# Moving the rounding of the PEER gate weights from the Vector engine to the Scalar engine and reordering the main expert loop around it

A Trainium2 kernel in raw Bass, reviewed for correctness before it was run.

## The reference

~~~python
import math
import jax, jax.numpy as jnp
from jax import lax
import numpy as np
D_MODEL = 1024
BATCH = 1
SEQ = 512
DEPTH = 1
CHUNK = 64
D_MIX = D_MODEL
D_POOL = D_MIX // 2
D_LRU = D_MIX - D_POOL
POOL_WINDOWS = (2, 4, 8, 16)
POOL_GROUPS = len(POOL_WINDOWS)
POOL_GW = D_POOL // POOL_GROUPS
LRU_HEADS = 8
LRU_HD = D_LRU // LRU_HEADS
CONV_W = 4
LRU_C = 8.0
PEER_HEADS = 8
PEER_NKEYS = 128
PEER_N = PEER_NKEYS * PEER_NKEYS
PEER_DKEY = 256
PEER_TOPK = 16
PEER_BLOCK = 128
LN_EPS = 1e-5
ALPHA = (2.0 * DEPTH) ** 0.25
BETA = (8.0 * DEPTH) ** -0.25
kernel_name = "hybrid_pool_rglru_peer_deepnorm_adaln"
def layer_norm(x, g, b):
    xf = x.astype(jnp.float32)
    mu = jnp.mean(xf, axis=-1, keepdims=True)
    var = jnp.mean(jnp.square(xf - mu), axis=-1, keepdims=True)
    y = (xf - mu) * lax.rsqrt(var + LN_EPS)
    return (y * g.astype(jnp.float32) + b.astype(jnp.float32)).astype(x.dtype)
def pool_mixer(p, w_grp, scale):
    B, S, _ = p.shape
    pf = p.astype(jnp.float32).reshape(B, S, POOL_GROUPS, POOL_GW)
    cs = jnp.cumsum(pf, axis=1)
    count = jnp.arange(1, S + 1, dtype=jnp.float32)
    outs = []
    for g, w in enumerate(POOL_WINDOWS):
        cg = cs[:, :, g]
        lag = jnp.pad(cg[:, :S - w], ((0, 0), (w, 0), (0, 0)))
        mean = (cg - lag) / jnp.minimum(count, float(w))[None, :, None]
        outs.append(mean - pf[:, :, g])
    y = jnp.stack(outs, axis=2).astype(p.dtype)
    y = jnp.einsum('bsgi,gij->bsgj', y, w_grp).reshape(B, S, D_POOL)
    return y * scale
def _lin_rec_combine(left, right):
    a1, b1 = left
    a2, b2 = right
    return a1 * a2, a2 * b1 + b2
def rglru_mixer(xr, yg, conv_w, conv_b, wa, ba, wx, bx, lam):
    B, S, _ = xr.shape
    xc = lax.conv_general_dilated(xr, conv_w, window_strides=(1,), padding=((CONV_W - 1, 0),),
                                  dimension_numbers=('NWC', 'WIO', 'NWC'),
                                  feature_group_count=D_LRU) + conv_b
    xh = xc.reshape(B, S, LRU_HEADS, LRU_HD)
    r = jax.nn.sigmoid(jnp.einsum('bshi,hij->bshj', xh, wa) + ba).reshape(B, S, D_LRU)
    i = jax.nn.sigmoid(jnp.einsum('bshi,hij->bshj', xh, wx) + bx).reshape(B, S, D_LRU)
    log_a = -LRU_C * jax.nn.softplus(-lam.astype(jnp.float32)) * r.astype(jnp.float32)
    a = jnp.exp(log_a)
    b = jnp.sqrt(-jnp.expm1(2.0 * log_a)) * (i * xc).astype(jnp.float32)
    _, h = lax.associative_scan(_lin_rec_combine, (a, b), axis=1)
    return h.astype(xr.dtype) * jax.nn.gelu(yg)
def peer(h, w_q, k1, k2, u, v):
    B, S, D = h.shape
    T = B * S
    half = PEER_DKEY // 2
    hf = h.reshape(T, D)
    q = (hf @ w_q).reshape(T, PEER_HEADS, PEER_DKEY).astype(jnp.float32)
    q = (q - jnp.mean(q, -1, keepdims=True)) * lax.rsqrt(jnp.var(q, -1, keepdims=True) + LN_EPS)
    s1 = jnp.einsum('thd,nd->thn', q[..., :half], k1.astype(jnp.float32))
    s2 = jnp.einsum('thd,nd->thn', q[..., half:], k2.astype(jnp.float32))
    v1, i1 = lax.top_k(s1, PEER_TOPK)
    v2, i2 = lax.top_k(s2, PEER_TOPK)
    cand = (v1[..., :, None] + v2[..., None, :]).reshape(T, PEER_HEADS, PEER_TOPK * PEER_TOPK)
    vs, j = lax.top_k(cand, PEER_TOPK)
    e = (jnp.take_along_axis(i1, j // PEER_TOPK, axis=-1) * PEER_NKEYS
         + jnp.take_along_axis(i2, j % PEER_TOPK, axis=-1))
    g = jax.nn.softmax(vs, axis=-1).astype(h.dtype)
    nb = T // PEER_BLOCK
    hk = PEER_HEADS * PEER_TOPK
    xb_all = hf.reshape(nb, PEER_BLOCK, D)
    eb_all = e.reshape(nb, PEER_BLOCK, hk)
    gb_all = g.reshape(nb, PEER_BLOCK, hk)
    def block(args):
        xb, eb, gb = args
        act = jax.nn.gelu(jnp.einsum('td,tkd->tk', xb, u[eb]))
        return jnp.einsum('tk,tkd->td', gb * act, v[eb])
    out = lax.map(block, (xb_all, eb_all, gb_all))
    return out.reshape(B, S, D)
def setup_inputs(seed: int = 0) -> dict:
    key = jax.random.key(seed)
    ks = jax.random.split(key, 32)
    f32 = jnp.float32
    D = D_MODEL
    L = DEPTH
    def nrm(k, shape, s):
        return jax.random.normal(k, shape, f32) * s
    gate_slots = jnp.repeat(jnp.array([0.0, 0.0, 1.0, 0.0, 0.0, 1.0], f32), D)
    a_c = jax.random.uniform(ks[15], (L, D_LRU), f32, 0.9, 0.999)
    a0 = a_c ** (1.0 / LRU_C)
    return {
        "x": nrm(ks[0], (BATCH, SEQ, D), 1.0),
        "c": nrm(ks[1], (BATCH, D), 1.0),
        "ln0_g": 1.0 + nrm(ks[2], (D,), 0.02),
        "ln0_b": nrm(ks[3], (D,), 0.02),
        "ada_w": nrm(ks[4], (L, D, 6 * D), 0.2 * D ** -0.5),
        "ada_b": gate_slots + nrm(ks[5], (L, 6 * D), 0.02),
        "w_in": nrm(ks[6], (L, D, D_POOL + 2 * D_LRU), D ** -0.5),
        "pool_w": nrm(ks[7], (L, POOL_GROUPS, POOL_GW, POOL_GW), POOL_GW ** -0.5),
        "pool_scale": 1.0 + nrm(ks[8], (L, D_POOL), 0.02),
        "conv_w": nrm(ks[9], (L, CONV_W, 1, D_LRU), CONV_W ** -0.5),
        "conv_b": nrm(ks[10], (L, D_LRU), 0.02),
        "lru_wa": nrm(ks[11], (L, LRU_HEADS, LRU_HD, LRU_HD), LRU_HD ** -0.5),
        "lru_ba": nrm(ks[12], (L, LRU_HEADS, LRU_HD), 0.02),
        "lru_wx": nrm(ks[13], (L, LRU_HEADS, LRU_HD, LRU_HD), LRU_HD ** -0.5),
        "lru_bx": nrm(ks[14], (L, LRU_HEADS, LRU_HD), 0.02),
        "lru_lambda": jnp.log(a0) - jnp.log1p(-a0),
        "w_out": nrm(ks[16], (L, D_MIX, D), BETA * D_MIX ** -0.5),
        "ln1_g": 1.0 + nrm(ks[17], (L, D), 0.02),
        "ln1_b": nrm(ks[18], (L, D), 0.02),
        "peer_wq": nrm(ks[19], (L, D, PEER_HEADS * PEER_DKEY), D ** -0.5),
        "peer_k1": nrm(ks[20], (L, PEER_NKEYS, PEER_DKEY // 2), (PEER_DKEY // 2) ** -0.5),
        "peer_k2": nrm(ks[21], (L, PEER_NKEYS, PEER_DKEY // 2), (PEER_DKEY // 2) ** -0.5),
        "peer_u": nrm(ks[22], (L, PEER_N, D), D ** -0.5),
        "peer_v": nrm(ks[23], (L, PEER_N, D), BETA),
        "ln2_g": 1.0 + nrm(ks[24], (L, D), 0.02),
        "ln2_b": nrm(ks[25], (L, D), 0.02),
    }
def reference(x, c, ln0_g, ln0_b, ada_w, ada_b, w_in, pool_w, pool_scale, conv_w, conv_b,
              lru_wa, lru_ba, lru_wx, lru_bx, lru_lambda, w_out, ln1_g, ln1_b,
              peer_wq, peer_k1, peer_k2, peer_u, peer_v, ln2_g, ln2_b):
    x = layer_norm(x, ln0_g, ln0_b)
    cond = jax.nn.silu(c)
    for l in range(DEPTH):
        mod = cond @ ada_w[l] + ada_b[l]
        sh1, sc1, g1, sh2, sc2, g2 = [m[:, None, :] for m in jnp.split(mod, 6, axis=-1)]
        h = x * (1.0 + sc1) + sh1
        z = h @ w_in[l]
        zp = z[..., :D_POOL]
        zx = z[..., D_POOL:D_POOL + D_LRU]
        zg = z[..., D_POOL + D_LRU:]
        y_pool = pool_mixer(zp, pool_w[l], pool_scale[l])
        y_lru = rglru_mixer(zx, zg, conv_w[l], conv_b[l], lru_wa[l], lru_ba[l],
                            lru_wx[l], lru_bx[l], lru_lambda[l])
        y = jnp.concatenate([y_pool, y_lru], axis=-1) @ w_out[l]
        x = layer_norm(ALPHA * x + g1 * y, ln1_g[l], ln1_b[l])
        h = x * (1.0 + sc2) + sh2
        y = peer(h, peer_wq[l], peer_k1[l], peer_k2[l], peer_u[l], peer_v[l])
        x = layer_norm(ALPHA * x + g2 * y, ln2_g[l], ln2_b[l])
    return x
_drawn_inputs = setup_inputs
def setup_inputs(seed=0):
    import zlib
    import numpy as np
    out = dict(_drawn_inputs(seed))
    spreads = {}
    factors = {'lru_ba': 19.445, 'lru_bx': 5.725, 'ln2_g': 8.167, 'ln2_b': 8.021, 'pool_scale': 2.791}
    for name, (base, spread) in spreads.items():
        noise = np.random.default_rng([zlib.crc32(name.encode()), seed]).standard_normal(out[name].shape)
        drawn = base * np.exp(spread * noise) if base else spread * noise
        out[name] = __import__('jax').numpy.asarray(drawn.astype(out[name].dtype))
    for name, factor in factors.items():
        out[name] = (out[name] * factor).astype(out[name].dtype)
    return out
~~~

## The kernel before

This version passed the check below.

Parts that the change does not touch are left out, as marked.

~~~python
from contextlib import ExitStack
import concourse.bass as bass
from concourse import mybir
from concourse.alu_op_type import AluOpType as ALU
F32 = mybir.dt.float32
F32R = mybir.dt.float32r
F16 = mybir.dt.float16
U32 = mybir.dt.uint32
ACT = mybir.ActivationFunctionType
AX = mybir.AxisListType
P = 128
D = 1024
KD = D // P
S = 512
TB = S // P
NMOD = 6
WINDOWS = (2, 4, 8, 16)
NG = len(WINDOWS)
CONV_W = 4
H = 8
DK = 256
NK = 128
K = 16
PICKS = H * K
CHUNK_C = 512
PIECES = ([("ada", j) for j in range(4)] + [("win", 1), ("ada", 4), ("ada", 5), ("win", 0), ("ada", 6), ("ada", 7)]
          + [("win", 2), ("ada", 8), ("ada", 9), ("wout", 0), ("wout", 1), ("ada", 10)]
          + [("wq", 0), ("ada", 11), ("wq", 1), ("wq", 2), ("wq", 3)])
GATE_PIECES = (4, 5, 10, 11)
SLOTS = 4
SLOT_OF = [n % SLOTS for n in range(len(PIECES) - 5)] + [0, 3, 1, 2, 3]
CAND_A = 4 * K
CAND = CAND_A + (K - 4) * 4
LN_EPS = 1e-5
ALPHA = 2.0 ** 0.25
LRU_C = 8.0
DROPPED = -3.0e38
PAD_P = max(WINDOWS)
PAD_C = 4
NT = NK
GT = 2
RT = 2 * GT
OUTS = 2 * TB
NGROUP = NT // GT
LAST = NGROUP - GT
TOK = 2
PAIRS = 4
BATCH = PAIRS * TOK
BUFS = 4
STAGE_T = 64
NST = S // STAGE_T
T_TURN, T_RANK, T_SCATTER, T_STORE = 26, 28, 4 * TB, 20
T_EARLY = T_RANK + T_SCATTER + T_STORE
GATE_UP = 2.0 ** 15
COLS = {}
# ... lines 56 to 61 left out
NCOLS = _n
ROWS = ("ln0_g", "ln0_b", "ln1_g", "ln1_b", "ln2_g", "ln2_b", "gate1_b", "gate2_b")
FIN_POOL = 3
BANKS_X = (2, 3, 4, 5)
BANKS_H = (4, 5, 0, 1)
NZ = 12
Y_BANKS = 6
BANKS_RANK = (7, 1)
BANKS_SCATTER = (7, 6)
AT_SCORES = (6, 12)
AT_EXP = 24
C_ID, C_IOTA, C_ONE, C_MEAN, C_EPS, C_CNT = 0, P, 2 * P, 3 * P, 3 * P + 1, 3 * P + 2
NCONST = C_CNT + NG * PAD_P
class Chain:
    def __init__(self, eng, sem, reg=None, per=0):
        self.eng, self.sem, self.reg, self.per, self.n = eng, sem, reg, per, 0
    def link(self, ins):
        ins.then_inc(self.sem, 1)
        self.n += 1
        self.eng.wait_ge(self.sem, self.n if self.reg is None else self.reg * self.per + self.n)
def build(nc, x, cols, rows, consts, ada_w, w_in, w_out, wq, pool_w, wa, wx, k1t, k2t, ut, v, out):
    ctx = ExitStack()
    with ctx:
        def sb(name, shape, dt=F32):
            return ctx.enter_context(nc.sbuf_tensor(name, shape, dt))
        def sem(name):
            return ctx.enter_context(nc.semaphore(name))
        gates = nc.dram_tensor("gates_dram", [NT // 2, P, NST, 2 * STAGE_T], F32, kind="Internal").ap()
        early = nc.dram_tensor("early_dram", [T_EARLY, P, S], F32, kind="Internal").ap()
        bank = [ctx.enter_context(nc.psum_tensor(f"bank{i}", [P, 512], F32)) for i in range(8)]
# ... lines 92 to 109 left out
        ARENA = 23552
        wbuf = before.enter_context(nc.sbuf_tensor("wbuf", [P, SLOTS * KD * CHUNK_C], F32))
        arena = before.enter_context(nc.sbuf_tensor("arena", [P, ARENA], F32))
# ... lines 113 to 129 left out
        inv_count = cst[:, C_CNT:C_CNT + NG * PAD_P].rearrange("p (g w) -> p g w", g=NG)
        def vec(name, j=None):
            a, b = COLS[name]
            return col[:, a:b] if j is None else col[:, a + j:a + j + 1]
# ... lines 134 to 155 left out
        AFTER_Z = (8192 + 5120)
# ... lines 157 to 247 left out
        def _(sp):
            for tb in range(TB):
                sp.dma_start(xt[:, tb, :], x[tb * P:(tb + 1) * P, :]).then_inc(s_x[tb], 16)
            for n, (name, j) in enumerate(PIECES):
                slot = SLOT_OF[n]
                if (name, j) in (("win", 0), ("wq", 3)):
                    sp.wait_ge(s_hlo, KD if name == "win" else 2 * KD)
                if slot in SLOT_OF[:n]:
                    sp.wait_ge(*used_up(max(m for m in range(n) if SLOT_OF[m] == slot)))
# ... lines 257 to 303 left out
            def load_group(i, r):
                g = i * RT + r
                if not isinstance(i, int) or T_EARLY + GT + 1 + g + RT < NT:
                    load_u(i, T_EARLY + GT + 1 + r)
                for j in range(GT):
                    s = (GT * (r + 1) + j) % RT
                    tile = i * (GT * RT) + (GT * (r + 1) + j)
                    if not isinstance(i, int) or tile + RT < NT:
                        sp.wait_ge(s_vlo, tile + 1)
                        sp.dma_start(v_raw[:, s:s + 1, :], v[bass.ds(tile + RT, 1)].rearrange("a p n -> p a n")
                                     ).then_inc(s_v[s], 16)
                s, pair = (r + 1) % RT, i * RT + (r + 1)
                if not isinstance(i, int) or pair + RT < NGROUP:
                    sp.wait_ge(s_w, i * (GT * RT) + (GT * (r + 1) + 1))
                    sp.dma_start(early_in[:, s:s + 1, :], early[bass.ds(pair + RT, 1)].rearrange("a p n -> p a n")
                                 ).then_inc(s_early[s], 16)
                if not isinstance(i, int) or pair + 2 < NGROUP:
                    sp.wait_ge(s_w, i * (GT * RT) + (GT * (r + 1) + 2))
                    sp.dma_start(gate_in[:, s % 2:s % 2 + 1].rearrange("p a b j t -> p a (b j t)"),
                                 gates[bass.ds(pair + 2, 1)].rearrange("a p b n -> p a (b n)")
                                 ).then_inc(s_g[s % 2], 16)
            for s in range(GT):
                sp.wait_ge(s_vlo, s + 1)
                sp.dma_start(v_raw[:, s, :], v[RT + s]).then_inc(s_v[s], 16)
            sp.wait_ge(s_w, 1)
            sp.dma_start(early_in[:, 0, :], early[RT]).then_inc(s_early[0], 16)
            sp.wait_ge(s_w, GT)
            sp.dma_start(gate_in[:, 0], gates[2].rearrange("p b (j t) -> p b j t", j=2)).then_inc(s_g[0], 16)
            for r in range(RT):
# ... lines 333 to 343 left out
        def _(pool):
# ... lines 345 to 359 left out
            def affine(nth, n):
# ... lines 361 to 364 left out
                if n < TB:
                    pool.tensor_tensor(xt[:, tb, :], xt[:, tb, :], row_g[:, :], ALU.mult).then_inc(s_x0mul, 1)
                else:
                    pool.wait_ge(s_x0mul, TB * nth + tb + 1)
                    pool.tensor_tensor(xt[:, tb, :], xt[:, tb, :], row_b[:, :], ALU.add).then_inc(s_x0, 1)
# ... lines 370 to 429 left out
            for n in range(T_EARLY - T_STORE - 1, T_EARLY):
# ... lines 431 to 433 left out
                split_u(0, GT + n)
            with pool.Fori(0, NT // RT - 1) as i:
                for c in range(GT, GT + RT):
                    split_v(c % RT, i * RT + c)
            for n in range(NT - GT, NT):
                split_v(n % RT, n)
            pool.wait_ge(s_rows, 96)
# ... lines 441 to 446 left out
        def _(act):
# ... lines 448 to 464 left out
            def hi_weights(n):
                if n < NZ:
                    wait_piece(act, "win", win_order[n // 4])
                    if n >= 2:
                        act.wait_ge(s_zmm, n - 1)
                else:
                    m = n - NZ
                    act.wait_ge(s_centre, m // 2 + 1)
                    if m >= 2:
                        act.wait_ge(s_qmm, m - 1)
                act.activation(u_hi[:, n % 2], weights(n), ACT.Copy).then_inc(s_wthi, 1)
            root_of_variance(0)
            hi_weights(0)
# ... lines 478 to 480 left out
            for n in range(12):
                dst = (zx[:, n % 4, PAD_C:], zp[:, n % 4, PAD_P:], zg[:, n % 4, :])[n // 4]
                act.wait_ge(s_zmm, n + 1)
                act.activation(dst, bank[n % 2][:, :], ACT.Copy).then_inc(s_zev, 1)
                if n + 2 < NZ:
                    hi_weights(n + 2)
# ... lines 487 to 493 left out
            for g in range(NG):
                act.wait_ge(s_poolmm, g + 1)
                act.activation(yT[:, g, :], bank[(6, 0)[g % 2]][:, :], ACT.Copy, scale=vec("pool_scale", g)
                               ).then_inc(s_poolev, 1)
            act.wait_ge(s_decay, 1)
# ... lines 499 to 507 left out
            root_of_variance(1)
            def queries(i, par, h, first):
                if not first:
                    act.wait_ge(s_smm, h - 1)
                for half in range(2):
                    act.wait_ge(s_qmm, h * 2 + (half + 1))
                    act.activation(qT[:, par, half, :], bank[half][:, :], ACT.Copy)
                    act.activation(sq[:, par, half, :], bank[half][:, :], ACT.Square).then_inc(s_qev, 1)
                    if h + 1 < H:
# ... lines 517 to 520 left out
            modulate(1, BANKS_H, scale2, bias2)
            def scores(par, h, first):
                act.wait_ge(s_smm, h + 1)
                if not first:
                    act.wait_ge(s_routed, h - 1)
                for b in range(2):
                    act.activation(s_all[:, par, 2 * b:2 * b + 2, :],
                                   bank[(2, 5)[par] + b][:, :].rearrange("p (t n) -> p t n", t=2), ACT.Copy
                                   ).then_inc(s_sev, 1)
            def hi_u(i, c):
                act.wait_ge(s_u[c % RT], i * 16 + 16 * (c // RT + 1))
                if c >= GT or not isinstance(i, int):
                    act.wait_ge(s_amm, i * RT + (c - (GT - 1)))
                act.activation(u_hi[:, c % GT], u_raw[:, c % RT], ACT.Copy).then_inc(s_uhi, 1)
            def early_gelu(i, c, banks):
                act.wait_ge(s_amm, i * RT + (c + 1))
                if c >= GT or not isinstance(i, int):
                    act.wait_ge(s_spill[c % GT], i * 32 + 16 * (c // GT))
                act.activation(gelu_out[:, c % GT, :], bank[banks[c % GT]][:, :], ACT.Gelu_apprx_tanh
# ... lines 540 to 547 left out
            for h in range(2, H):
                queries(0, h % 2, h, False)
                behind = 1 if h < H // 2 else 2
                if h not in (H // 2, H - 1):
                    scores((h - behind) % 2, h - behind, h - behind < 2)
            hi_u(0, 0)
# ... lines 554 to 564 left out
            for n, (dst, scale) in enumerate(((i1T, 1.0), (i2T, 1.0), (wT[:, 0:S // 2], GATE_UP),
                                              (wT[:, S // 2:], GATE_UP))):
                act.wait_ge(s_scmm, n + 1)
                src_at = slice(0, S) if n < 2 else slice((n - 2) * S // 2, (n - 1) * S // 2)
                made = bank[n][:, src_at]
                if n < 2:
                    made = made.rearrange("p (b t) -> p b t", t=BATCH)
                act.activation(dst, made, ACT.Copy, scale=scale).then_inc(s_scev, 1)
            for n in range(T_TURN, T_RANK):
                early_gelu(0, n, BANKS_SCATTER)
            with act.Fori(0, TB) as i:
                for s in range(RT):
                    b = s // 2
                    if s % 2 == 0:
                        act.wait_ge(s_stage[b], i * 16 + 16)
                    for q in range(8):
                        act.wait_ge(s_scmm, i * (P // 4) + (4 + s * 8 + q + 1))
                        at = (s % 2) * 32 + 4 * q
                        dst = stage[b][:, :, at:at + 4].rearrange("p i t -> p t i")
                        act.activation(dst, bank[q % 4][:, :].rearrange("p (t i) -> p t i", t=4), ACT.Copy,
                                       scale=1.0 / GATE_UP).then_inc(s_scev, 1)
                    early_gelu(i, T_RANK + s, BANKS_SCATTER)
            def hi_v(s, landed, free):
                act.wait_ge(s_v[s], landed)
                if free is not None:
                    act.wait_ge(s_vmm, free)
                act.activation(v_hi[:, s, :], v_raw[:, s, :], ACT.Copy).then_inc(s_vhi, 1)
            for n in range(T_STORE):
                early_gelu(0, T_RANK + T_SCATTER + n, BANKS_SCATTER)
                if n == T_STORE - 3:
                    act.wait_ge(s_stage[1], 16 * (TB + 1))
                    for j in range(GT):
                        hi_v(j, 16, None)
            def gelu(i, c, stored, used):
                act.wait_ge(s_amm, i * RT + (c + 1))
                if stored:
                    act.wait_ge(s_spill[c % GT], 16 * T_EARLY // GT)
                else:
                    act.wait_ge(s_w, used)
                act.activation(gelu_out[:, c % GT, :], bank[c % RT][:, :], ACT.Gelu_apprx_tanh).then_inc(s_act, 1)
            def group(i, r):
                g = i * RT + r
                for j in range(GT):
                    n = GT * (r + 1) + j
                    first = isinstance(i, int) and g == 0
                    hi_v(n % RT, i * (16 * GT) + 16 * (n // RT + 1), None if first else i * (RT * OUTS) + r * OUTS)
                gelu(i, T_EARLY + 1 + r, isinstance(i, int) and g == 0, i * (GT * RT) + GT * r)
                if not isinstance(i, int) or T_EARLY + GT + 1 + g < NT:
                    hi_u(i, T_EARLY + GT + 1 + r)
            gelu(0, T_EARLY, True, 0)
            hi_u(0, T_EARLY + GT)
            for r in range(RT):
                group(0, r)
            with act.Fori(1, NGROUP // RT - 2) as i:
                for r in range(RT):
                    group(i, r)
            for g in range(NGROUP - 2 * RT, LAST + 1):
                group(g // RT, g % RT)
            for tb in range(TB):
                act.wait_ge(s_ff, tb + 1)
                act.activation(sd[:, tb:tb + 1], mv[:, tb, 1:2], ACT.Sqrt, bias=eps).then_inc(s_fsd, 1)
                act.wait_ge(s_frs, tb + 1)
                act.activation(xt[:, tb, :], xt[:, tb, :], ACT.Identity, bias=nmean[:, tb:tb + 1],
                               scale=rstd[:, tb:tb + 1]).then_inc(s_fnorm, 1)
        @block.tensor
        def _(pe):
            def modulation(j):
                n = ada_order.index(j)
                pe.wait_ge(s_part, n + 1)
                if j in GATE_PIECES:
                    mm = pe.matmul(bank[(6, 3)[j % 2]][:, :], ones, part[:, n % 2, :], start=True, stop=True)
                else:
                    for m in range(4):
                        mm = pe.matmul(bank[7][:, 4 * j + m:4 * j + m + 1], part[:, n % 2, m * P:(m + 1) * P],
                                       ones[:, 0:1], start=True, stop=True)
                mm.then_inc(s_modmm, 1)
            def transposes(nth, banks, chunks=range(KD)):
                pe.wait_ge(s_ln, TB * (nth + 1))
                for k in chunks:
                    if k >= len(banks):
                        pe.wait_ge(s_h, KD * nth + k - len(banks) + 1)
                    for tb in range(TB):
                        mm = pe.transpose(bank[banks[k % len(banks)]][:, tb * P:(tb + 1) * P],
                                          xt[:, tb, k * P:(k + 1) * P], ident)
                    mm.then_inc(s_tr, 1)
            def thrice(out, k, n, pairs):
                (a_hi, a_lo), (b_hi, b_lo) = pairs
                pe.matmul(out, a_hi, b_hi, start=(k == 0), stop=False)
                pe.matmul(out, a_hi, b_lo, start=False, stop=False)
                return pe.matmul(out, a_lo, b_hi, start=False, stop=(k == n - 1))
            pe.wait_ge(s_cst, 16)
            transposes(0, BANKS_X, range(4))
            for j in range(4):
                modulation(j)
            transposes(0, BANKS_X, range(4, KD))
            for n in range(12):
                pe.wait_ge(s_wtlo, n + 1)
# ... lines 662 to 700 left out
            for n in range(2 * TB):
                if n >= Y_BANKS:
                    pe.wait_ge(s_yres, n - Y_BANKS + 1)
                mixer_output(n, range(NG if n < Y_BANKS else 0, KD)).then_inc(s_ymm, 1)
            transposes(1, BANKS_H)
            pe.wait_ge(s_yres, 2 * TB)
            modulation(10)
            modulation(11)
            def queries(par, h, first):
                for half in range(2):
                    pe.wait_ge(s_wtlo, NZ + 2 * h + half + 1)
                    if not first:
                        pe.wait_ge(s_qev, h * 2 + (half - 1))
                    for k in range(KD):
                        if first:
                            pe.wait_ge(s_hlo, KD + k + 1)
                        mm = thrice(bank[half][:, :], k, KD, ((u_hi[:, half, k, :], u_lo[:, half, k, :]),
                                                              (h_hi[:, k, :], h_lo[:, k, :])))
                    mm.then_inc(s_qmm, 1)
            def scores(par, h, first, var_at):
                pe.wait_ge(s_qev, h * 2 + 2)
                if not first:
                    pe.wait_ge(s_sev, h * 2 - 2)
                for tb in range(TB):
# ... lines 725 to 750 left out
            scores(0, H - 2, False, static_at(H - 2))
            def expert_inputs(i, c, b, free, chunks=range(KD)):
                if 0 in chunks:
                    pe.wait_ge(s_ulo, i * RT + (c + 1))
                    if free is not None:
                        pe.wait_ge(s_act, free)
                for k in chunks:
                    mm = thrice(bank[b][:, :], k, KD, ((u_hi[:, c % GT, k, :], u_lo[:, c % GT, k, :]),
# ... lines 759 to 762 left out
            for c in range(RT):
                if c == GT:
                    scores(1, H - 1, False, static_at(H - 1))
                expert_inputs(0, c, BANKS_RANK[c % GT], c - (GT - 1) if c >= GT else None)
            with pe.Fori(1, T_TURN // RT) as i:
                for c in range(RT):
# ... lines 769 to 801 left out
            for c in range(T_RANK + T_SCATTER, T_EARLY):
                expert_inputs(0, c, BANKS_SCATTER[c % GT], c - (GT - 1))
            def values(o, n, first, slots, j0=0, total=GT):
                t, d = slice(o // 2 * P, (o // 2 + 1) * P), slice(o % 2 * 512, (o % 2 + 1) * 512)
                if not first:
                    pe.wait_ge(s_acc, n - 3)
                for j, s in enumerate(slots, j0):
                    mm = thrice(bank[4 + o % 4][:, :], j, total, ((w_hi[:, s, t], w_lo[:, s, t]),
                                                                       (v_hi[:, s, d], v_lo[:, s, d])))
                if j == total - 1:
                    mm.then_inc(s_vmm, 1)
            def group(i, r):
                c = T_EARLY + 1 + r
                expert_inputs(i, c, c % RT, i * RT + (c - (RT - 1)))
                pe.wait_ge(s_wlo, i * (GT * RT) + GT * (r + 1))
                pe.wait_ge(s_vlo, i * (GT * RT) + GT * (r + 1))
                for o in range(OUTS):
                    first = isinstance(i, int) and i == 0 and r == 0 and o < 4
                    values(o, i * (RT * OUTS) + (r * OUTS + o), first, range(r * GT % RT, r * GT % RT + GT))
            pe.wait_ge(s_scev, 4 + S // 4)
            expert_inputs(0, T_EARLY, T_EARLY % RT, T_EARLY - (RT - 1))
# ... lines 823 to 828 left out
            for g in range(NGROUP - 2 * RT, LAST):
                group(g // RT, g % RT)
            c = NT - 1
            expert_inputs(0, c, c % RT, c - (RT - 1))
            last = LAST * OUTS
            pe.wait_ge(s_wlo, NT - GT)
            pe.wait_ge(s_vlo, NT - GT)
            for o in range(OUTS // 2):
                values(o, last + o, False, range(GT), 0, RT)
            pe.wait_ge(s_wlo, NT)
            pe.wait_ge(s_vlo, NT)
            for o in range(OUTS // 2):
                values(o, last + o, True, range(GT, RT), GT, RT)
            for o in range(OUTS // 2, OUTS):
                values(o, last + o, False, range(RT), 0, RT)
        @block.vector
        def _(ve):
# ... lines 846 to 858 left out
            def partial_modulation(j):
# ... lines 860 to 863 left out
                for k in range(KD):
                    if k == 0:
                        link(ve.tensor_scalar(part[:, n % 2, :], piece("ada", j)[:, k, :], silu_c[:, k:k + 1],
                                              None, ALU.mult))
                        continue
                    last = ve.scalar_tensor_tensor(out=part[:, n % 2, :], in0=piece("ada", j)[:, k, :],
# ... lines 870 to 890 left out
            def low_input(nth, banks, scale, bias):
                ve.wait_ge(s_part, len(ada_order) if nth else 4)
                ve.wait_ge(s_sc, nth + 1)
                for k in range(KD):
# ... lines 895 to 918 left out
            ve.wait_ge(s_expl, 1)
            link(ve.tensor_scalar(z, e, 2.0, None, ALU.add))
            link(ve.reciprocal(r, z))
            link(ve.tensor_tensor(z, e, r, ALU.mult))
            link(ve.tensor_tensor(z2, z, z, ALU.mult))
            link(ve.tensor_scalar(p, z2, 1.0 / 19, None, ALU.mult))
            for n in range(17, 1, -2):
                link(ve.scalar_tensor_tensor(out=p, in0=p, scalar=1.0 / n, in1=z2, op0=ALU.add, op1=ALU.mult))
            link(ve.scalar_tensor_tensor(out=p, in0=p, scalar=1.0, in1=z, op0=ALU.add, op1=ALU.mult))
            link(ve.scalar_tensor_tensor(out=p, in0=p, scalar=2.0, in1=m, op0=ALU.mult, op1=ALU.add))
            ve.tensor_scalar(decay, p, -LRU_C, None, ALU.mult)
            ve.tensor_scalar(ndecay, p, LRU_C, None, ALU.mult).then_inc(s_decay, 1)
            ve.wait_ge(s_zero, 6)
            for t in range(CONV_W):
                for c in range(4):
                    w = vec("conv_w", 4 * t + c)
                    shifted = zx[:, c, PAD_C - CONV_W + 1 + t:PAD_C - CONV_W + 1 + t + S]
                    if t == 0:
                        ve.wait_ge(s_zev, c + 1)
                        last = ve.tensor_scalar(xc[:, c, :], shifted, w, vec("conv_b", c), ALU.mult, ALU.add)
                    else:
                        last = ve.scalar_tensor_tensor(out=xc[:, c, :], in0=shifted, scalar=w, in1=xc[:, c, :],
                                                       op0=ALU.mult, op1=ALU.add)
# ... lines 942 to 995 left out
            def scaled_means(i):
                ve.tensor_scalar(hmean[:, bass.ds(i * 2, 1), :], hsum[:, bass.ds(i * 2, 1), :],
                                 -1.0 / DK, None, ALU.mult).then_inc(s_hmean, 1)
                ve.tensor_scalar(hmean[:, bass.ds(i * 2 + 1, 1), :], hsum[:, bass.ds(i * 2 + 1, 1), :],
                                 -1.0 / DK, None, ALU.mult).then_inc(s_hmean, 1)
            ve.wait_ge(s_rowg, 2)
            ve.wait_ge(s_x0, TB)
            ve.wait_ge(s_lru, 4)
            partial_modulation(10)
            for tb in range(TB):
# ... lines 1006 to 1017 left out
                if tb:
                    normalise(1, tb - 1)
                else:
                    partial_modulation(11)
                    wait_piece(ve, "wq", 0)
                    link(head_means(0))
                    scaled_means(0)
            normalise(1, TB - 1)
            def top_k(parts, step, done=None):
                for val, idx, data in parts:
                    last = ve.max(val[:, 0:8], data)
# ... lines 1029 to 1044 left out
            def route(par, h, chain):
# ... lines 1046 to 1063 left out
                ve.tensor_copy(vs[:, :, bass.ds(h * K, K)], c_val)
                ve.tensor_scalar(dci[0], ci, 2, None, ALU.logical_shift_right)
                ve.tensor_scalar(dci[1], ci, 4, None, ALU.logical_shift_right)
                ve.tensor_scalar(dci[2], ci, 12, None, ALU.bitwise_and)
                step(ve.tensor_scalar(dci[3], ci, 3, None, ALU.bitwise_and))
                ve.scalar_tensor_tensor(out=ka, in0=dci[0], scalar=-12.0, in1=dci[1], op0=ALU.add, op1=ALU.max)
                step(ve.scalar_tensor_tensor(out=low, in0=ci, scalar=float(CAND_A), in1=dci[2],
# ... lines 1071 to 1095 left out
            w4 = wt.rearrange("p t (h k) -> p t h k", h=H)
            full = [P, TB, H, K]
            link(ve.tensor_tensor(v4, v4, pk[:, 1, :].rearrange("p (h t) -> p t h", h=H).unsqueeze(3).to_broadcast(full),
                                  ALU.mult))
            ve.tensor_tensor(w4, v4, v4[:, :, :, 0:1].to_broadcast(full), ALU.subtract).then_inc(s_shift, 1)
            ve.tensor_copy(key_of, iota.unsqueeze(2).to_broadcast([P, P, TOK]))
            ve.wait_ge(s_exp, 1)
            link(ve.tensor_reduce(pk[:, 2, :].rearrange("p (t h) -> p t h", t=TB), v4, AX.X, ALU.add))
            link(ve.reciprocal(pk[:, 3, :], pk[:, 2, :]))
            ve.tensor_tensor(w4, v4, pk[:, 3, :].rearrange("p (t h) -> p t h", t=TB).unsqueeze(3).to_broadcast(full),
                             ALU.mult).then_inc(s_wt, 1)
            ve.wait_ge(s_scev, 4)
            for b in range(2):
                ve.sem_inc(s_stage[b], 16)
            wT_b = wT.rearrange("p (b t) -> p b t", t=BATCH)
            ve.tensor_copy(wTh, wT_b).then_inc(s_keyof, 1)
            ve.wait_ge(s_keyof, 1)
            ve.tensor_tensor(wTl, wT_b, wTh, ALU.subtract).then_inc(s_keyof, 1)
            ve.wait_ge(s_keyof, 2)
            both = [P, 2, PAIRS, P, TOK]
            def split_u(i, c):
                ve.wait_ge(s_uhi, i * RT + (c + 1))
                ve.tensor_tensor(u_lo[:, c % GT], u_raw[:, c % RT], u_hi[:, c % GT].bitcast(F32), ALU.subtract
                                 ).then_inc(s_ulo, 1)
            def index_onehots(i, m):
                if m >= BUFS or not isinstance(i, int):
                    ve.wait_ge(s_scmm, i * (P // 4) + (4 + 2 * (m - BUFS + 1)))
                ve.tensor_tensor(onehot[m % BUFS], key_of.unsqueeze(1).unsqueeze(1).to_broadcast(both),
                                 of_batch(iT, i * (P // BATCH) + m), ALU.is_equal).then_inc(s_onehot, 1)
            def gate_onehots(i, m):
                ve.wait_ge(s_onehot, i * (P // BATCH) + (m + 1))
                ve.tensor_tensor(gate[m % BUFS], onehot[m % BUFS][:, 0:1].to_broadcast(both),
                                 of_batch(wThl, i * (P // BATCH) + m), ALU.mult).then_inc(s_hot, 1)
            def batches(i):
                for m in range(0, P // BATCH, 2):
                    index_onehots(i, m)
                    index_onehots(i, m + 1)
                    gate_onehots(i, m)
                    gate_onehots(i, m + 1)
                    if m % BUFS == BUFS - 2:
                        split_u(i, T_RANK + GT - 1 + m // BUFS)
            ve.wait_ge(s_ulo, T_RANK + 1)
            batches(0)
            with ve.Fori(1, TB) as i:
                batches(i)
            def weigh(i, c, free):
                s, j, n = c % RT, c % GT, i * (GT * RT) + c
                if j == 0:
                    ve.wait_ge(s_early[c // GT % RT], i * 16 + 16 * (c // (GT * RT) + 1))
                else:
                    ve.wait_ge(s_act, i * RT + (T_EARLY + c // GT + 1))
                g = c // GT
                ve.wait_ge(s_g[g % 2], i * 32 + 16 * (g // 2 + 1))
                made = (early_in[:, g % RT, :] if j == 0 else gelu_out[:, g % GT, :])
                ve.tensor_tensor(w_full[:, j, :].rearrange("p (b t) -> p b t", b=NST),
                                 made.rearrange("p (b t) -> p b t", b=NST), gate_in[:, g % 2, :, j, :], ALU.mult
                                 ).then_inc(s_w, 1)
                if free is not None:
                    ve.wait_ge(s_vmm, free)
                ve.wait_ge(s_w, n + 1)
                ve.tensor_copy(w_hi[:, s, :], w_full[:, j, :]).then_inc(s_whi, 1)
                ve.wait_ge(s_whi, n + 1)
                ve.tensor_tensor(w_lo[:, s, :], w_full[:, j, :], w_hi[:, s, :].bitcast(F32), ALU.subtract
                                 ).then_inc(s_wlo, 1)
            def add_up(o, n):
                ve.wait_ge(s_vmm, n + 1)
                part = acc[:, o // 2, (o % 2) * 512:(o % 2 + 1) * 512]
                ve.tensor_tensor(part, part, bank[4 + o % 4][:, :], ALU.add).then_inc(s_acc, 1)
            def group(i, r):
                g = i * RT + r
                first = isinstance(i, int) and g == 0
                for j in range(GT):
                    weigh(i, GT * (r + 1) + j, None if first else i * (RT * OUTS) + r * OUTS)
                if not isinstance(i, int) or T_EARLY + GT + 1 + g < NT:
                    split_u(i, T_EARLY + GT + 1 + r)
                if not first:
                    ve.wait_ge(s_acc, i * (RT * OUTS) + r * OUTS)
                for o in range(OUTS):
                    add_up(o, i * (RT * OUTS) + (r * OUTS + o))
            ve.wait_ge(s_scmm, 4 + S // 4)
            weigh(0, 0, None)
            weigh(0, 1, None)
            ve.wait_ge(s_zacc, 1)
            ve.wait_ge(s_ulo, T_EARLY + GT)
            split_u(0, T_EARLY + GT)
            for r in range(RT):
                group(0, r)
            with ve.Fori(1, NGROUP // RT - 2) as i:
                for r in range(RT):
                    group(i, r)
            for g in range(NGROUP - 2 * RT, LAST):
                group(g // RT, g % RT)
            last_sum = LAST * OUTS
            ve.wait_ge(s_acc, last_sum)
            ve.wait_ge(s_rowg, 4)
            ve.wait_ge(s_x0, 2 * TB)
            ve.wait_ge(s_rows, 96)
            link = Chain(ve, s_cf).link
            for tb in range(TB):
                last = ve.tensor_tensor(acc[:, tb, :], acc[:, tb, :], row_gate[:, :], ALU.mult)
            link(last)
            for tb in range(TB):
                last = ve.scalar_tensor_tensor(out=xt[:, tb, :], in0=xt[:, tb, :], scalar=ALPHA, in1=acc[:, tb, :],
                                               op0=ALU.mult, op1=ALU.add)
            link(last)
            for n in range(NT - GT, NT):
                weigh(0, n, last_sum)
            ve.wait_ge(s_wlo, NT)
            def scale_and_bias(tb):
                ve.wait_ge(s_fsd, tb + 1)
                link(ve.reciprocal(rstd[:, tb:tb + 1], sd[:, tb:tb + 1]))
                ve.scalar_tensor_tensor(out=nmean[:, tb:tb + 1], in0=mv[:, tb, 0:1], scalar=-1.0,
                                        in1=rstd[:, tb:tb + 1], op0=ALU.mult, op1=ALU.mult).then_inc(s_frs, 1)
            for tb in range(TB):
                for half in range(2):
                    o = 2 * tb + half
                    ve.wait_ge(s_vmm, last_sum + o + 1)
                    ve.tensor_tensor(w_full[:, half, :], bank[4 + o % 4][:, :], row_gate[:, half * 512:(half + 1) * 512],
                                     ALU.mult).then_inc(s_acc, 1)
                    piece_x = xt[:, tb, half * 512:(half + 1) * 512]
                    ve.wait_ge(s_acc, last_sum + o + 1)
                    link(ve.tensor_tensor(piece_x, piece_x, w_full[:, half, :], ALU.add))
                    last = ve.bn_stats(st[:, tb, half, :], piece_x)
                link(last)
                ve.bn_aggr(mv[:, tb, :], st[:, tb, :, :]).then_inc(s_ff, 1)
                if tb:
                    scale_and_bias(tb - 1)
            scale_and_bias(TB - 1)
            for tb in range(FIN_POOL, TB):
                ve.wait_ge(s_fnorm, tb + 1)
                link(ve.tensor_tensor(xt[:, tb, :], xt[:, tb, :], row_g[:, :], ALU.mult))
                ve.tensor_tensor(xt[:, tb, :], xt[:, tb, :], row_b[:, :], ALU.add).then_inc(s_fin[tb], 1)
STEPS_ROUTE = 13
def constants():
    import numpy as np
    a = np.zeros((P, NCONST), np.float32)
    a[:, C_ID:C_ID + P] = np.eye(P)
    a[:, C_IOTA:C_IOTA + P] = np.arange(P)
    a[:, C_ONE:C_ONE + P] = 1.0
    a[:, C_MEAN] = 1.0 / DK
    a[:, C_EPS] = LN_EPS
    for g, w in enumerate(WINDOWS):
        for t in range(PAD_P):
            a[:, C_CNT + g * PAD_P + t] = 1.0 / min(t + 1, w)
    return a
def kernel(x, c, ln0_g, ln0_b, ada_w, ada_b, w_in, pool_w, pool_scale, conv_w, conv_b,
           lru_wa, lru_ba, lru_wx, lru_bx, lru_lambda, w_out, ln1_g, ln1_b,
           peer_wq, peer_k1, peer_k2, peer_u, peer_v, ln2_g, ln2_b):
    import numpy as np
    import concourse.bacc as bacc
    from concourse.bass_utils import run_bass_kernel_spmd
    def chunks(a):
# ... lines 1248 to 1255 left out
    arrays = {
# ... lines 1257 to 1259 left out
        "k1t": np.asarray(peer_k1)[0].T, "k2t": np.asarray(peer_k2)[0].T,
        "ut": np.asarray(peer_u)[0].reshape(NGROUP, GT, P, KD, P).transpose(1, 0, 4, 3, 2).reshape(NT, P, KD, P),
        "v": np.asarray(peer_v)[0].reshape(NT, P, D),
    }
    arrays = {n: np.ascontiguousarray(a) for n, a in arrays.items()}
    nc = bacc.Bacc("TRN2", target_bir_lowering=False, num_devices=1)
    ins = {n: nc.dram_tensor(n + "_dram", a.shape, F32, kind="ExternalInput").ap() for n, a in arrays.items()}
    out = nc.dram_tensor("out_dram", (S, D), F32, kind="ExternalOutput").ap()
# ... lines 1268 to 1272 left out
~~~

## The change

In the main expert loop the Vector engine formed each weight tile, rounded it to its high part and subtracted to get the low part, all in one run. The change gives the rounding into `w_hi` to the Scalar engine through a new `high_weights`, and splits the Vector work into `weigh` (the product) and `low_weights` (the remainder). The remainder is taken two accumulations into each group, so the Vector engine can add up matmul results while the Scalar engine rounds. New waits on `s_w`, `s_wlo` and `s_vmm`, with the wait on `s_whi` that was already there, carry the handover.

~~~diff
--- before.py
+++ after.py
@@ -607,13 +607,23 @@
                 for j in range(GT):
                     n = GT * (r + 1) + j
                     first = isinstance(i, int) and g == 0
                     hi_v(n % RT, i * (16 * GT) + 16 * (n // RT + 1), None if first else i * (RT * OUTS) + r * OUTS)
+                free = None if isinstance(i, int) and g == 0 else i * (RT * OUTS) + r * OUTS
+                high_weights(i, GT * (r + 1), free)
                 gelu(i, T_EARLY + 1 + r, isinstance(i, int) and g == 0, i * (GT * RT) + GT * r)
                 if not isinstance(i, int) or T_EARLY + GT + 1 + g < NT:
                     hi_u(i, T_EARLY + GT + 1 + r)
+                high_weights(i, GT * (r + 1) + 1, free)
+            def high_weights(i, c, free):
+                if free is not None:
+                    act.wait_ge(s_vmm, free)
+                act.wait_ge(s_w, i * (GT * RT) + (c + 1))
+                act.activation(w_hi[:, c % RT, :], w_full[:, c % GT, :], ACT.Copy).then_inc(s_whi, 1)
             gelu(0, T_EARLY, True, 0)
             hi_u(0, T_EARLY + GT)
+            for n in range(GT):
+                high_weights(0, n, None)
             for r in range(RT):
                 group(0, r)
             with act.Fori(1, NGROUP // RT - 2) as i:
                 for r in range(RT):
@@ -1137,10 +1147,12 @@
             ve.wait_ge(s_ulo, T_RANK + 1)
             batches(0)
             with ve.Fori(1, TB) as i:
                 batches(i)
-            def weigh(i, c, free):
-                s, j, n = c % RT, c % GT, i * (GT * RT) + c
+            def weigh(i, c):
+                j = c % GT
+                if c >= GT:
+                    ve.wait_ge(s_wlo, i * (GT * RT) + (c - GT + 1))
                 if j == 0:
                     ve.wait_ge(s_early[c // GT % RT], i * 16 + 16 * (c // (GT * RT) + 1))
                 else:
                     ve.wait_ge(s_act, i * RT + (T_EARLY + c // GT + 1))
@@ -1149,12 +1161,12 @@
                 made = (early_in[:, g % RT, :] if j == 0 else gelu_out[:, g % GT, :])
                 ve.tensor_tensor(w_full[:, j, :].rearrange("p (b t) -> p b t", b=NST),
                                  made.rearrange("p (b t) -> p b t", b=NST), gate_in[:, g % 2, :, j, :], ALU.mult
                                  ).then_inc(s_w, 1)
+            def low_weights(i, c, free):
+                s, j, n = c % RT, c % GT, i * (GT * RT) + c
                 if free is not None:
                     ve.wait_ge(s_vmm, free)
-                ve.wait_ge(s_w, n + 1)
-                ve.tensor_copy(w_hi[:, s, :], w_full[:, j, :]).then_inc(s_whi, 1)
                 ve.wait_ge(s_whi, n + 1)
                 ve.tensor_tensor(w_lo[:, s, :], w_full[:, j, :], w_hi[:, s, :].bitcast(F32), ALU.subtract
                                  ).then_inc(s_wlo, 1)
             def add_up(o, n):
@@ -1164,18 +1176,23 @@
             def group(i, r):
                 g = i * RT + r
                 first = isinstance(i, int) and g == 0
                 for j in range(GT):
-                    weigh(i, GT * (r + 1) + j, None if first else i * (RT * OUTS) + r * OUTS)
+                    weigh(i, GT * (r + 1) + j)
                 if not isinstance(i, int) or T_EARLY + GT + 1 + g < NT:
                     split_u(i, T_EARLY + GT + 1 + r)
                 if not first:
                     ve.wait_ge(s_acc, i * (RT * OUTS) + r * OUTS)
                 for o in range(OUTS):
+                    if o == OUTS // 4:
+                        for j in range(GT):
+                            low_weights(i, GT * (r + 1) + j, None if first else i * (RT * OUTS) + r * OUTS)
                     add_up(o, i * (RT * OUTS) + (r * OUTS + o))
             ve.wait_ge(s_scmm, 4 + S // 4)
-            weigh(0, 0, None)
-            weigh(0, 1, None)
+            for n in range(GT):
+                weigh(0, n)
+            for n in range(GT):
+                low_weights(0, n, None)
             ve.wait_ge(s_zacc, 1)
             ve.wait_ge(s_ulo, T_EARLY + GT)
             split_u(0, T_EARLY + GT)
             for r in range(RT):
@@ -1198,9 +1215,11 @@
                 last = ve.scalar_tensor_tensor(out=xt[:, tb, :], in0=xt[:, tb, :], scalar=ALPHA, in1=acc[:, tb, :],
                                                op0=ALU.mult, op1=ALU.add)
             link(last)
             for n in range(NT - GT, NT):
-                weigh(0, n, last_sum)
+                weigh(0, n)
+            for n in range(NT - GT, NT):
+                low_weights(0, n, last_sum)
             ve.wait_ge(s_wlo, NT)
             def scale_and_bias(tb):
                 ve.wait_ge(s_fsd, tb + 1)
                 link(ve.reciprocal(rstd[:, tb:tb + 1], sd[:, tb:tb + 1]))
~~~

## The check

The check is the build for the chip, then a run in the instruction-level simulator with its race detector on. The run must end, and the outputs must be finite and agree with the reference within bounds. The ways it can end:

A. it passes
B. a data race: two accesses to the same memory (SBUF, PSUM or DRAM) that nothing orders, a PSUM bank conflict among them
C. a semaphore race: a wait that different increments can meet, or an increment or clear that is not ordered with a wait and can change what the wait sees
D. deadlock or hang: instructions wait on each other for ever, whether the build finds the cycle, the simulator stops, or the run times out
E. NaN or inf turns up in an output or on the way
F. wrong values: finite, but they differ from the reference by more than the check allows
G. a read of memory that was never written or still holds another tile's data, or an access out of bounds
H. the build refuses the kernel: no space, an operand or instruction that the hardware rules do not allow, or a check of the builder such as low-precision accumulation
I. the chip stops the program with an error

## The review, before the run

Notation: g = 4i + r is the group. In group g the Vector and Scalar engines prepare tiles n = 2g+2 and 2g+3, and TensorE multiplies tiles 2g and 2g+1.

**`w_full` (two slots, n % 2).**
- `weigh` writes it. `high_weights` reads it after `act.wait_ge(s_w, i * (GT * RT) + (c + 1))`, which is n+1.
- `low_weights` reads it after `s_whi >= n+1`. The explicit `s_w` wait on the Vector engine is gone, but ACT raises `s_whi` only after seeing `s_w >= n+1`, so the order is transitive. This matters because, as the VectorE page of the Trainium skill says, program order alone does not make a same-engine read-after-write safe.
- Reuse is guarded by `ve.wait_ge(s_wlo, i * (GT * RT) + (c - GT + 1))`, which is n-1, so tile n-2 has its remainder. That remainder waited for `s_whi`, so ACT's read is finished too.
- The tail reuses `w_full` as scratch after `ve.wait_ge(s_wlo, NT)`. Safe.

**`w_hi` and `w_lo` (four slots).**
- The previous tenant of tile n's slot is n-4 = 2g-2 or 2g-1, read by TensorE in group g-1.
- Both writers wait for `s_vmm >= 8g`, the count after that group. TensorE had waited for `s_wlo >= 2g`, which also covers the Vector read of the old `w_hi`.
- Tiles 0 to 3 are first uses, so `None` is right. Whatever held that memory earlier is ordered as before: the old first write followed `s_w >= 1`, and so does the new one, behind the Vector wait on `s_scmm`.
- Tail: tiles 126 and 127 use slots 2 and 3, with free = 15·32 + 16 = 496 = `last_sum`. Tiles 124 and 125 stay untouched in slots 0 and 1.

**Counts.** ACT rounds 2 tiles, then 2 in each of groups 0..62, which makes 128. Vector remainders are 2 + 62·2 + 2 = 128. The dynamic loops cover groups 4..55 on both engines. `s_whi` now has ACT as its only incrementer among the lines shown.

**Deadlock, the least trusted place.** ACT's `gelu` now sits behind `high_weights` for the first tile.
- Group g: ACT needs `weigh(2g+2)`, which needs the Vector engine to have left group g-1. That needs `s_vmm = 8g`, which `hi_v` already required.
- `weigh(2g+3)` needs `gelu(65+g)`. That needs TensorE's `expert_inputs` at the head of its group g, which comes before its `s_wlo` wait. It also needs `split_u(65+g)`, done in Vector group g-2 or, for the first tiles, on Pool (tile 65) and on the Vector engine before group 0 (tile 66).
- `split_u(67+g)` needs `hi_u`, which ACT issues before the second `high_weights`. No circle forms.
- Remainders at `o == 2` need `s_whi` up to 2g+4, and ACT needs only `s_w` values already given. The two earlier `add_up` calls need TensorE group g, whose weights came from Vector group g-1.
- Start: `gelu(64)` and `hi_u(66)` precede rounding tile 0. `weigh(0, 1)` needs only `gelu(64)`. No visible SP wait depends on `s_wlo`.
- Tail: `gelu(127)` now follows `weigh(126)`, which follows the Vector waits on `s_rows`, `s_rowg` and `s_x0`. This would hang only if one of those needed `gelu(127)`. The rows feed the layer norm, and Pool's late `split_v` needs `hi_v(126)` and `hi_v(127)`, which still precede `high_weights`. The row loads are not shown, so some doubt remains.

**Loads.** SP frees `early_in` and `gate_in` on `s_w`, still raised by the product that reads them. `gelu_out` is still held by `used` = 2g.

**PSUM.** The new ACT work is SBUF only. The banks of `gelu` and `add_up` are unchanged.

**Build and numerics.** An ACT `Copy` rounding F32 data into a high part is already used for `u_hi` and `v_hi`, and the remainder absorbs any difference in rounding. `high_weights` is defined after `group` but before its first call. ACT's loop gains about eight register-valued wait targets, fewer than the Vector loop already holds.

Chances: A 86%, B 4%, C 2%, D 4%, E 0.5%, F 1.5%, G 0.5%, H 1%, I 0.5%.

Forecast: A

## The result

The version passed the check. It also gave the right result on a Trainium2 chip.

## An earlier try

An earlier version of this change failed with a data race:

~~~text
RaceCondition: Single-core race (core 0)
WRITE(w_full) without proper synchronization with prior op READ(w_full) which is DVE instruction #1055, but this WRITE is only synchronized with DVE instructions through #1054.
Prior Instruction I-7378 : DVE TensorTensor wait:S[weighted_hi_ready]>=1 out=[dt.float32r@w_lo_set:[[2048, 128], [1, 512]]] in=[dt.float32@w_full_set:[[1024, 128], [1, 512]], dt.float32@w_hi_set:[[2048, 128], [1, 512]]] op=AluOpType.subtract  update:S[weighted_lo_ready]++1
Current Instruction I-7387 : DVE TensorTensor wait:S[gate_pair_landed1]>=16 out=[dt.float32@w_full_set:[[1024, 128], [1, 512]]] in=[dt.float32@early_in_set+512:[[2048, 128], [1, 512]], dt.float32@gate_in_set+1024:[[2048, 128], [128, 8], [1, 64]]] op=AluOpType.mult  update:S[expert_weighted]++1
Prior Instruction Traceback:
  File
~~~

From that version to this one:

~~~diff
--- before.py
+++ after.py
@@ -1144,18 +1144,20 @@
                     gate_onehots(i, m + 1)
                     if m % BUFS == BUFS - 2:
                         split_u(i, T_RANK + GT - 1 + m // BUFS)
             ve.wait_ge(s_ulo, T_RANK + 1)
             batches(0)
             with ve.Fori(1, TB) as i:
                 batches(i)
             def weigh(i, c):
                 j = c % GT
+                if c >= GT:
+                    ve.wait_ge(s_wlo, i * (GT * RT) + (c - GT + 1))
                 if j == 0:
                     ve.wait_ge(s_early[c // GT % RT], i * 16 + 16 * (c // (GT * RT) + 1))
                 else:
                     ve.wait_ge(s_act, i * RT + (T_EARLY + c // GT + 1))
                 g = c // GT
                 ve.wait_ge(s_g[g % 2], i * 32 + 16 * (g // 2 + 1))
                 made = (early_in[:, g % RT, :] if j == 0 else gelu_out[:, g % GT, :])
                 ve.tensor_tensor(w_full[:, j, :].rearrange("p (b t) -> p b t", b=NST),
                                  made.rearrange("p (b t) -> p b t", b=NST), gate_in[:, g % 2, :, j, :], ALU.mult
~~~

## Why

**`w_full`, the place where the earlier try broke.** The tool message can be counted out to a trip. The prior read waits for `S[weighted_hi_ready]>=1` and reads slot 0, so it is `low_weights(0, 0, None)`. The later write uses `early_in_set+512`, `gate_in_set+1024` and `w_full` slot 0, so it is `weigh(0, 2)` in group 0. That product waited only for its two loads.

The old code had hidden this need. Its `weigh(0, 1)` ran after tile 0's remainder and held `ve.wait_ge(s_w, n + 1)`, a wait on a product issued later on the same Vector queue. The phrase "only synchronized with DVE instructions through #1054" fits a detector that counts everything before a completed instruction as done. In the new order both products precede both remainders. `low_weights(0, 1, None)` then proves through `s_whi` only that tile 1's product ended, and no later wait covers tile 0's remainder.

The passing version adds `ve.wait_ge(s_wlo, i * (GT * RT) + (c - GT + 1))`. For c = 2 this is `s_wlo >= 1`, exactly tile 0's remainder. In general it is n-1, which counts tile n-2, the last tenant of the slot. ACT's read of that slot is covered too, because each remainder waited for `s_whi`. These two lines are the only difference from the failing version, so they decide the case.

By the code, the wait seems to matter only at the start. In the groups, `add_up` for o = 6 waits for a matmul that itself waited for `add_up` o = 2 (`pe.wait_ge(s_acc, n - 3)`), which follows the remainders. No run with the wait only at the start is shown.

A target one lower would give `s_wlo >= 0` at c = 2 and leave the same race. A target one higher would hang: `weigh(0, 3)` would need tile 2's remainder, which stands later in the same Vector queue. Neither was run.

**The order inside ACT's group.** The code runs `high_weights` for tile 2g+2, then `gelu(65+g)`, then `hi_u`, then `high_weights` for tile 2g+3. The product of tile 2g+3 waits for `s_act` at 66+g, which is `gelu(65+g)`. Had both roundings stood before `gelu`, ACT would wait at the second one for a Vector product that itself waits for a `gelu` placed later in ACT's queue. Not run.

**`w_hi` and `w_lo`.** From tile 4 on, tile n's slot last held tile n-4, used by TensorE in group g-1. `act.wait_ge(s_vmm, free)` and the matching Vector wait use 8g, the count after that group. In the tail both sides use 496.

**Counts.** ACT rounds 2 + 63·2 = 128 tiles. The Vector engine forms 2 + 62·2 + 2 = 128 remainders.

**Numbers.** `w_lo` is `w_full` minus the `w_hi` actually stored. A different rounding on ACT moves the split between the two parts, and the remainder carries the difference, up to the rounding of `w_lo` itself.

The evidence does not settle whether the change saves time, as no timings are shown. It also does not settle which other waits are redundant.

## On a chip

A simulator pass leaves timing on silicon open. A Vector read right after a Vector write with no wait between them is a real hazard there: the VectorE page of the Trainium skill reports stale reads after writes, measured in spite of the pipeline drain. The earlier try's race was a write after a read, which that measurement does not cover. Here the stated chip result was right, though nothing shown says how many runs that was or what the chip would have done with the earlier, racing version.

## The review in hindsight

The forecast was right. The deciding step was to pair the write of `w_full` with the remainder that last read it, and to check the number: "which is n-1, so tile n-2 has its remainder." The earlier failure shows that the version without this line fails the check. The review instead gave the title of least trusted place to the deadlock question; that caution was fair, since the order of `gelu` between the two `high_weights` calls does carry the design.

One gap is real but did no harm. The review noted that the Vector engine's own `s_w` wait was gone and, for that wait's part in `w_full`, checked the read after the write. It did not name the other ordering on `w_full` that the wait had given for free. In the old code it had also covered the previous tile's remainder, and that was exactly what the earlier try lost. The review closed the point by checking the new wait on `s_wlo`.

## What to carry to other kernels

When a step moves from one engine to another, list what the removed same-engine waits were ordering besides their named operand, including the write that reuses a buffer after an earlier read. Count the replacement wait against the slot's last tenant at the first reuse, where no steady-state handshake has yet run. The detector reported a write after a read between two instructions of one Vector queue as a race, so this check does not accept program order on the Vector engine in place of a wait.
